# A change to a kernel

A Trainium2 kernel in raw Bass. Each change is traced through the code before it is run; then its result is given, and at the end why.

## The inputs

From the reference program:

~~~python
D_MODEL = 1024
BATCH = 1
SEQ = 256
DEPTH = 1
ATTN_HEADS = 8
HEAD_DIM = 64
ATTN_W = ATTN_HEADS * HEAD_DIM
MOBA_BLOCK = 256
MOBA_TOPK = 3
Q_CHUNK = 64
POOL_GROUPS = 4
POOL_GROUP_W = 128
POOL_W = POOL_GROUPS * POOL_GROUP_W
POOL_WINDOWS = (2, 4, 8, 16)
NUM_BUCKETS = 32
MAX_DISTANCE = 128
D_FF = 2816
CONV_W = 3
EPS = 1e-6
IN_W = 3 * ATTN_W + POOL_W + 2 * D_MODEL
DEPTH_2 = 2
N_MIXERS = 2
A_Q_HEADS = D_MODEL // HEAD_DIM
A_KV_HEADS = A_Q_HEADS // 4
A_GROUP = A_Q_HEADS // A_KV_HEADS
WINDOW = 128
B_HEADS = D_MODEL // HEAD_DIM
BLOCK = 128
REL_BUCKETS = 32
REL_MAX_DIST = 128
FORGET_BIAS_INIT = 2.0
N_A_LAYERS = (DEPTH_2 + 1) // 2
N_B_LAYERS = DEPTH_2 // 2
A_IN = (A_Q_HEADS + 2 * A_KV_HEADS) * HEAD_DIM
B_IN = 3 * B_HEADS * HEAD_DIM + B_HEADS
_drawn_inputs = setup_inputs
def setup_inputs(seed=0):
    out = dict(first_inputs(seed))
    for name, value in second_inputs(seed + 1).items():
        if name != "x":
            out[name + "_2"] = value
    return out
def setup_inputs(seed=0):
    import zlib
    import numpy as np
    out = dict(_drawn_inputs(seed))
    spreads = {}
    factors = {'ada_b': 3.575,
     'norm1_g': 8.0,
     'q_norm_g': 8.0,
     'k_norm_g': 8.0,
     'rel_bias': 8.0,
     'pool_scale': 8.0,
     'w_branch_attn': 6.409,
     'norm2_g': 8.0,
     'conv_b': 8.0,
     'norm_g_2': 7.436,
     'swa_q_g_2': 8.0,
     'swa_k_g_2': 8.0,
     'swa_sink_2': 64.0,
     'fox_b_f_2': 28.769,
     'fox_q_g_2': 8.0,
     'fox_k_g_2': 8.0}
    for name, (base, spread) in spreads.items():
        noise = np.random.default_rng([zlib.crc32(name.encode()), seed]).standard_normal(out[name].shape)
        drawn = base * np.exp(spread * noise) if base else spread * noise
        out[name] = __import__('jax').numpy.asarray(drawn.astype(out[name].dtype))
    for name, factor in factors.items():
        out[name] = (out[name] * factor).astype(out[name].dtype)
    return out
~~~

## The kernel

This version passes the check below. Parts that the changes do not touch are left out, as marked.

~~~python
from contextlib import ExitStack
import numpy as np
import concourse.bass as bass
from concourse import mybir
F32 = mybir.dt.float32
F32R = mybir.dt.float32r
BF16 = mybir.dt.bfloat16
ALU = mybir.AluOpType
ACT = mybir.ActivationFunctionType
P = 128
D = 1024
T = 256
KD = D // P
FF = 2816
HD = 64
UNIT = 2048
CW = 256
NBUF = 3
PRO_PE = [0, 2]
PRO_DVE = [1, 3, 4, 5, 6, 7]
PRO = len(PRO_PE)
FIT = FF // CW
PAIRS = (FIT - 1) // 2
EPS = 1e-6
NEG = -1e30
LOWEST = -3e38
KINDS = ["moba", "conv", "ffn", "swa", "ffn", "ffn", "fox", "ffn"]
NUNITS = {"moba": 24, "conv": 3 * FIT, "ffn": 3 * FIT, "swa": 10, "fox": 16}
N_ADA = [16, 12, 12, 12, 12, 12, 12, 0]
W0 = [sum(NUNITS[k] for k in KINDS[:s]) for s in range(len(KINDS) + 1)]
A0 = [len(PRO_DVE) + sum(N_ADA[:s]) for s in range(len(KINDS) + 1)]
FFN_NO = [sum(k in ("conv", "ffn") for k in KINDS[:s]) for s in range(len(KINDS))]
HEADS = {"moba": 8, "swa": 16, "fox": 16}
HEAD0 = [sum(HEADS.get(k, 0) for k in KINDS[:s]) for s in range(len(KINDS))]
QK_UNITS = {"moba": [0, 1, 2, 3], "swa": [0, 2, 3, 4, 5], "fox": list(range(8))}
QK0 = [sum(len(QK_UNITS.get(k, [])) for k in KINDS[:s]) for s in range(len(KINDS))]
V_UNITS = {"moba": [4, 5], "swa": [1], "fox": [8, 9, 10, 11]}
V0 = [sum(len(V_UNITS.get(k, [])) for k in KINDS[:s]) for s in range(len(KINDS))]
# ... lines 39 to 48 stand in the diff
def taken_by_dve(n):
    return n - taken_by_pe(n)
C_ADAB, C_N1, C_N2, C_NG2 = 0, 64, 72, 80
C_ADAB2, C_CONVB, C_PSCALE, C_GAIN = (128, 256), 200, 244, 248
C_CONVW = (328, 384, 428)
K_IDENT, K_HEADS, K_TRI, K_MASK, K_DUP, K_INV, K_END = 0, 128, 256, 384, 640, 896, 960
WINDOWS = (2, 4, 8, 16)
ROWS_LOADED = 23 * 16
SMALL_LOADED = 9 * 16
def at(base, i=None, per=0):
    return base if i is None else i * per + base
def build(nc, a, consts, buckets, out):
    ctx = ExitStack()
    with ctx:
        def sb(name, shape, dt=F32):
            return ctx.enter_context(nc.sbuf_tensor(name, shape, dt))
        def sem(name):
            return ctx.enter_context(nc.semaphore(name))
        raw = sb("raw", [P, NBUF, UNIT])
        hi = sb("hi", [P, NBUF, UNIT], F32R)
        lo = sb("lo", [P, NBUF, UNIT], F32R)
        ada = sb("ada", [P, 2, KD, CW])
        ada_sum = sb("ada_sum", [P, 2, CW])
        xT = sb("xT", [P, KD, T])
        h_hi = sb("h_hi", [P, KD, T], F32R)
        h_lo = sb("h_lo", [P, KD, T], F32R)
        QT = sb("QT", [P, 8, T])
        KT = sb("KT", [P, 8, T])
        V = sb("V", [P, 2, D])
# ... lines 78 to 93 left out
        c_act = sb("c_act", [P, 16])
# ... lines 95 to 107 left out
        banks = [ctx.enter_context(nc.psum_tensor(f"bank{b}", [P, 512], F32)) for b in range(8)]
        A, G, M, S = banks[0:4], banks[4:6], banks[6], banks[7]
# ... lines 110 to 127 left out
        ada_full = [sem(f"ada_full{n}") for n in range(2)]
# ... lines 129 to 140 left out
        ada_direct = sem("ada_direct")
# ... lines 142 to 176 left out
        def ada_source(s, b):
            if s == 0:
                return ada_1[:, :, 2 * D + CW * b:2 * D + CW * (b + 1)]
            l, stage = divmod(s - 1, 3)
# ... lines 181 to 185 left out
        def unit_source(s, m):
            kind = KINDS[s]
            if kind == "moba":
# ... lines 189 to 191 left out
                if m < 20:
                    w = a["w_branch_attn"][0] if m % 2 == 0 else a["w_branch_pool"][0]
                    half = (m - 16) // 2
                    return all_rows(w)[:, :, 512 * half:512 * (half + 1)], 4
                return all_rows(a["w_out"][0])[:, :, CW * (m - 20):CW * (m - 19)], KD
            if kind == "swa":
# ... lines 198 to 212 left out
        def _(sp):
# ... lines 214 to 220 left out
            def load_ada(s, b, i=None):
                old = A0[s] + b - 2
                if old in DIRECT_UNITS:
                    sp.wait_ge(ada_direct, taken_by_pe(old) + 1)
# ... lines 225 to 227 left out
                slot = (A0[s] + b) % 2
                sp.dma_start(ada[:, slot, :, :], ada_source(s, n)).then_inc(ada_full[slot], 16)
# ... lines 230 to 232 left out
            for r in range(8):
# ... lines 234 to 240 left out
                else:
# ... lines 242 to 244 left out
                    sp.dma_start(ada[:, n % 2, :, :], src).then_inc(ada_full[n % 2], 16)
            for s, kind in enumerate(KINDS):
                if kind in HEADS:
                    after = ADA_AFTER[kind]
                    b = 0
                    for m in range(NUNITS[kind]):
                        load(W0[s] + m, *unit_source(s, m))
                        while b < N_ADA[s] and (m >= 2 * b if b < 2 else after[b - 2] + NBUF <= m):
                            load_ada(s, b)
                            b += 1
                    late = list(range(b, N_ADA[s]))
                else:
# ... lines 257 to 264 left out
                    for b in range(2 if N_ADA[s] else 0):
                        load_ada(s, b)
                    with sp.Fori(0, PAIRS) as i:
                        for e in range(2):
# ... lines 269 to 272 left out
                            if N_ADA[s]:
# ... lines 274 to 282 left out
        def _(pool):
# ... lines 284 to 313 left out
        def _(act):
# ... lines 315 to 320 left out
            def split_through(s, u):
                nonlocal next_hi
                while next_hi <= W0[s] + u and next_hi < W0[-1]:
                    split_hi(next_hi)
                    next_hi += 1
# ... lines 326 to 395 left out
            def exps(s, h):
# ... lines 397 to 401 left out
                if KINDS[s] == "swa":
                    ins = nc.scalar.activation(st[:, 6:8], st[:, 6:8], ACT.Exp)
                ins.then_inc(exp_done, 1)
            def pt_copy(s, h):
# ... lines 406 to 410 left out
                if KINDS[s] != "fox":
# ... lines 412 to 427 left out
            nc.scalar.activation(c_act[:, :], S[:, 0:16], ACT.Silu).then_inc(c_done, 1)
# ... lines 429 to 444 left out
            for s, kind in enumerate(KINDS):
                base = W0[s]
                norm_stats(s)
                split_through(0, 1)
# ... lines 449 to 458 left out
                elif kind == "moba":
                    for u in range(4):
                        split_through(s, u + 2)
# ... lines 462 to 466 left out
                    split_through(s, 6)
# ... lines 468 to 471 left out
                    for t in range(HEADS[kind] + 4):
                        attention_step(s, t)
                        if t == 2:
                            split_through(s, 7)
                            v_copy(s, 1)
                        if t in (4, 6):
                            split_through(s, 8 + (t - 4) // 2)
# ... lines 479 to 481 left out
                    for r in range(8):
                        split_through(s, 10 + r)
# ... lines 484 to 487 left out
                                             ACT.Sigmoid).then_inc(sig_ready, 1)
                        if r == 5:
                            for g in range(4):
                                act.wait_ge(pw_done, g // 2 * 2 + 2)
                                nc.scalar.activation(sq[:, g, :], A[g // 2][:, T * (g % 2):T * (g % 2 + 1)], ACT.Copy,
                                                     scale=cols[:, C_PSCALE + g:C_PSCALE + g + 1]).then_inc(ps_ready, 1)
                    split_through(s, NUNITS[kind] + 1)
                elif kind == "swa":
                    split_through(s, 2)
                    q_square(s, 0)
                    split_through(s, 3)
                    q_std(s, 0)
                    v_copy(s, 0)
                    split_through(s, 4)
                    q_copy(s, 0)
                    q_square(s, 2)
                    for q, u in enumerate(QK_UNITS[kind]):
                        if u >= 3:
                            split_through(s, u + 2)
                            q_std(s, q - 1)
                            if u >= 4:
                                q_copy(s, u - 2)
                            if u == 5:
                                for n in range(2):
                                    act.wait_ge(dup_done, n + 1)
                                    nc.scalar.activation(KT[:, 4 + 2 * n:6 + 2 * n, :].rearrange("p a b -> p (a b)"),
                                                         A[2 * n][:, :], ACT.Copy).then_inc(dup_ready, 1)
                            q_square(s, u)
                    q_copy(s, 4)
                    q_std(s, 4)
                    q_copy(s, 5)
                    for t in range(HEADS[kind] + 4):
                        attention_step(s, t)
                        if t == 4:
                            split_through(s, 8)
                    split_through(s, NUNITS[kind] + 1)
                else:
                    for u in range(8):
                        split_through(s, u + 2)
                        if u:
                            q_std(s, u - 1)
                        if u >= 2:
                            q_copy(s, u - 2)
                        if u == 1:
                            act.wait_ge(fz_ready, 2)
                            nc.scalar.activation(fz[:, 2, :], fz[:, 1, :], ACT.Exp).then_inc(f_exp, 1)
                            act.wait_ge(f_exp, 1)
                            nc.scalar.activation(fz[:, 3, :], fz[:, 2, :], ACT.Ln, bias=ones[:, 0:1]).then_inc(f_ln, 1)
                        q_square(s, u)
                    split_through(s, 10)
                    q_std(s, 7)
                    q_copy(s, 6)
                    v_copy(s, 0)
                    q_copy(s, 7)
                    for t in range(HEADS[kind] + 4):
                        attention_step(s, t)
                        if t in (3, 7, 11):
                            v = (t - 3) // 4 + 1
                            split_through(s, 10 + v)
                            v_copy(s, v)
                    split_through(s, NUNITS[kind] + 1)
        @block.vector
        def _(dve):
            pool_steps = 0
            def split_lo(w, i=None):
                dve.wait_ge(hi_ready, at(w + 1, i, 6))
                nc.vector.tensor_tensor(lo[:, split_of(w), :], raw[:, raw_of(w), :],
                                        hi[:, split_of(w), :].bitcast(F32), ALU.subtract).then_inc(lo_ready, 1)
            def ada_unit(s, b, i=None):
                ada_sum_of(A0[s] + b, 0 if s == 0 else 8, i)
            def ada_sum_of(n, c, i=None):
                slot, m = n % 2, taken_by_dve(n)
                dve.wait_ge(ada_full[slot], at(16 * (n // 2 + 1), i, 16))
                if m >= 2:
                    dve.wait_ge(ada_used, at(m - 1, i, 2))
                acc = ada_sum[:, m % 2, :]
                nc.vector.tensor_scalar(acc, ada[:, slot, 0, :], c_act[:, c:c + 1], None, ALU.mult).then_inc(ada_step, 1)
                for k in range(1, KD):
                    dve.wait_ge(ada_step, at(7 * m + k, i, 14))
                    nc.vector.scalar_tensor_tensor(acc, in0=ada[:, slot, k, :], scalar=c_act[:, c + k:c + k + 1],
                                                   in1=acc, op0=ALU.mult, op1=ALU.add
                                                   ).then_inc(ada_step if k < KD - 1 else ada_ready, 1)
            next_lo = 0
            def split_through(s, u):
                nonlocal next_lo
                while next_lo <= W0[s] + u:
                    split_lo(next_lo)
                    for b, m in enumerate(ADA_AFTER[KINDS[s]]):
                        if m == next_lo - W0[s] and b not in DIRECT[KINDS[s]]:
                            ada_unit(s, b)
                    next_lo += 1
            def mod_columns(s):
                par = s % 2
                if s == 0:
                    dve.wait_ge(pro_done, PRO)
                    dve.wait_ge(ada_used, len(PRO_DVE))
                    nc.vector.tensor_tensor(modc[:, 0, 0:16], M[:, 0:16], cols[:, 0:16], ALU.add).then_inc(mod_ready, 1)
                    dve.wait_ge(mod_ready, 1)
                    gain = C_N1
                elif s == 1:
                    dve.wait_ge(ada_used, taken_by_dve(A0[1]))
                    dve.wait_ge(ada_direct, taken_by_pe(A0[1]))
                    nc.vector.tensor_tensor(gate0[:, :], M[:, 0:8], cols[:, 16:24], ALU.add)
                    nc.vector.tensor_tensor(modc[:, 1, :], M[:, 8:32], cols[:, 24:48], ALU.add).then_inc(mod_ready, 1)
                    dve.wait_ge(mod_ready, 3)
                    gain = C_N2
                else:
                    l, stage = divmod(s - 2, 3)
                    first = C_ADAB2[l] + 24 * stage
                    dve.wait_ge(ada_used, taken_by_dve(A0[s]))
                    dve.wait_ge(ada_direct, taken_by_pe(A0[s]))
                    nc.vector.tensor_tensor(modc[:, par, :], M[:, 0:24], cols[:, first:first + 24], ALU.add).then_inc(mod_ready, 1)
# ... lines 600 to 625 left out
            def ffn_step(s, j, i=None):
# ... lines 627 to 629 left out
                if KINDS[s] == "conv":
                    def taps(q0):
                        dve.wait_ge(cv_ready, at(4 * j + q0 + 2, i, 8))
                        for back, c0, ready in ((1, C_CONVW[1], tap_done), (2, C_CONVW[0], conv_done)):
                            for q in (q0, q0 + 1):
                                tile = 2 * j + q % 2 + (FF // P) * (q // 2)
                                col = cols[:, c0 + tile:c0 + tile + 1] if i is None else cols[:, bass.ds(i * 4 + c0 + tile, 1)]
# ... lines 637 to 662 left out
                if N_ADA[s]:
# ... lines 664 to 670 left out
            def q_norm(s, u):
# ... lines 672 to 674 left out
                is_q, n = {"moba": (u < 2, u % 2), "swa": (u >= 2, u - 2 if u >= 2 else 0),
                           "fox": (u % 2 == 0, u // 2)}[kind]
                gain = C_GAIN + {"moba": 0, "swa": 2, "fox": 4}[kind] + (0 if is_q else 1)
# ... lines 678 to 680 left out
                if is_q and kind != "fox":
# ... lines 682 to 684 left out
            def max_of(s, h):
# ... lines 686 to 690 left out
                if kind == "fox":
# ... lines 692 to 700 left out
                least = sink[:, h:h + 1] if kind == "swa" else LOWEST
# ... lines 702 to 709 left out
                if kind == "swa":
# ... lines 711 to 714 left out
            def normalise(s, h):
# ... lines 716 to 718 left out
                if KINDS[s] == "swa":
# ... lines 720 to 722 left out
                dve.wait_ge(den_ready, n + 1 + (h + 1 if KINDS[s] == "swa" else 16 if KINDS[s] == "fox" else 0))
# ... lines 724 to 738 left out
            def out_units(s):
                kind = KINDS[s]
                for o in range(4):
                    u = OUT_UNITS[kind] + o
                    split_through(s, u + 1)
# ... lines 744 to 746 left out
                split_through(s, NUNITS[kind] + 1)
# ... lines 748 to 752 left out
            def pool_branch(g):
# ... lines 754 to 757 left out
                while shift < w:
# ... lines 759 to 768 left out
            def merge(half, splits):
                base = W0[0]
                flat = lambda ap: ap.rearrange("p a b -> p (a b)")
                pair = (2 * half, 2 * half + 1)
                ma = lambda n: work[:, 1024 * (n % 2):1024 * (n % 2) + 512]
                mb = lambda n: work[:, 1024 * (n % 2) + 512:1024 * (n % 2 + 1)]
                dve.wait_ge(unit_done, base + 17 + 2 * half)
                if half:
# ... lines 777 to 780 left out
                split_through(0, splits)
                dve.wait_ge(unit_done, base + 18 + 2 * half)
# ... lines 783 to 819 left out
            dve.wait_ge(f_hi_done, 1)
            nc.vector.tensor_tensor(f_lo[:, :, :], f_w[:, :, :], f_hi[:, :, :].bitcast(F32), ALU.subtract).then_inc(f_lo_done, 1)
            for s, kind in enumerate(KINDS):
                base = W0[s]
                norm_stats(s)
                if s == 0:
                    mod_columns(0)
                    split_through(0, 1)
                norm_apply(s)
                if kind in ("conv", "ffn"):
                    turns = PAIRS - (s == len(KINDS) - 1)
                    if N_ADA[s]:
                        ada_unit(s, 0)
                    ffn_step(s, 0)
                    with dve.Fori(0, turns) as i:
                        ffn_step(s, 1, i)
                        ffn_step(s, 2, i)
                    for j in range(1 + 2 * turns, FIT):
                        ffn_step(s, j)
                    next_lo = W0[s + 1] + 2
                    for n in range(KD):
                        if n in (0, 2, 4):
                            dve.wait_ge(acc_done, 3 * FFN_NO[s] + n // 2 + 1)
                        if n == 6:
                            dve.wait_ge(unit_done, W0[s + 1])
                        residual(s, n, A[n // 2][:, T * (n % 2):T * (n % 2 + 1)])
                elif kind == "moba":
                    for u in range(4):
                        split_through(s, u + 2)
# ... lines 849 to 859 stand in the diff
                            split_through(s, 8 + (t - 5) // 2)
                    dve.wait_ge(p_ready, 2)
                    for r in range(8):
                        split_through(s, 10 + r)
                        if r < 4:
                            pool_branch(r)
                        if r == 6:
                            pm = sq[:, :, :].rearrange("p a b -> p (a b)")
                            ph = o_hi[:, 4:8, :].rearrange("p a b -> p (a b)")
                            pl = o_lo[:, 4:8, :].rearrange("p a b -> p (a b)")
                            dve.wait_ge(ps_ready, 4)
                            nc.vector.tensor_copy(ph, pm).then_inc(phi_done, 1)
                            dve.wait_ge(phi_done, 1)
                            nc.vector.tensor_tensor(pl, pm, ph.bitcast(F32), ALU.subtract).then_inc(pool_split, 1)
                    split_through(s, 18)
                    dve.wait_ge(sig_ready, 8)
                    merge(0, 19)
                    split_through(s, 20)
                    merge(1, 21)
                    mod_columns(1)
                    out_units(s)
                elif kind == "swa":
                    for q, u in enumerate(QK_UNITS[kind]):
                        split_through(s, u + 2)
                        q_reciprocal(s, u)
                        if q:
                            q_norm(s, QK_UNITS[kind][q - 1])
                    q_norm(s, 5)
                    dve.wait_ge(bias_in, 32)
                    for t in range(HEADS[kind] + 5):
                        attention_step(s, t)
                        if t == 5:
                            split_through(s, 8)
                    out_units(s)
                else:
                    for u in range(8):
                        split_through(s, u + 2)
                        if u == 1:
                            dve.wait_ge(fl_done, 1)
                            nc.vector.tensor_tensor(fz[:, 0, :], A[0][:, 0:32], fb[:, :, :].rearrange("p a b -> p (a b)"),
                                                    ALU.add).then_inc(fz_ready, 1)
                            dve.wait_ge(fz_ready, 1)
                            nc.vector.scalar_tensor_tensor(fz[:, 1, :], in0=fz[:, 0, :], scalar=-1.0, in1=fz[:, 0, :],
                                                           op0=ALU.mult, op1=ALU.min).then_inc(fz_ready, 1)
                            dve.wait_ge(f_ln, 1)
                            nc.vector.scalar_tensor_tensor(fz[:, 4, :], in0=fz[:, 0, :], scalar=0.0, in1=fz[:, 3, :],
                                                           op0=ALU.min, op1=ALU.subtract).then_inc(lf_ready, 1)
                        if u == 3:
                            dve.wait_ge(cum_done, 1)
                            nc.vector.tensor_copy(Fq[:, :, :].rearrange("p a b -> p (a b)"), A[0][:, 64:96]).then_inc(fq_ready, 1)
                        if u == 5:
                            dve.wait_ge(ft_done, 1)
                            nc.vector.tensor_scalar(nFT[:, :], A[0][0:16, 128:128 + T], -1.0, None, ALU.mult).then_inc(nft_ready, 1)
                        q_reciprocal(s, u)
                        if u:
                            q_norm(s, u - 1)
                    split_through(s, 10)
                    q_norm(s, 7)
                    dve.wait_ge(bias_in, 48)
                    for t in range(HEADS[kind] + 5):
                        attention_step(s, t)
                        if t in (4, 8, 12):
                            split_through(s, 11 + (t - 4) // 4)
                    out_units(s)
                if s + 1 < len(KINDS) and s > 0:
                    mod_columns(s + 1)
            for b in range(4):
                dve.wait_ge(y_turned, b + 1)
                nc.vector.tensor_copy(V[:, b // 2, 512 * (b % 2):512 * (b % 2 + 1)], (G[0], G[1], M, S)[b][:, :]).then_inc(y_ready, 1)
        @block.tensor
        def _(pe):
            mm = nc.tensor.matmul
            def product(outp, wh, wl, xh, xl, start, stop):
                mm(outp, wh, xh, start=start, stop=False, skip_group_check=True)
                mm(outp, wh, xl, start=False, stop=False, skip_group_check=True)
                return mm(outp, wl, xh, start=False, stop=stop, skip_group_check=True)
            def unit_of(w, tiles):
                s = split_of(w)
                cut = lambda ap: ap[:, s, :].rearrange("p (k n) -> p k n", k=tiles)
                return cut(hi), cut(lo)
            def half(w, bank, n, xh=h_hi, xl=h_lo, last=True):
                if n == 0:
                    pe.wait_ge(lo_ready, w + 1)
                wh, wl = unit_of(w, KD)
                for k in range(KD):
                    ins = product(bank[:, T * n:T * (n + 1)], wh[:, k, P * n:P * (n + 1)], wl[:, k, P * n:P * (n + 1)],
                                  xh[:, k, :], xl[:, k, :], k == 0, k == KD - 1)
                if n == 1:
                    ins.then_inc(unit_done, 1)
            def unit(w, bank, i=None, **kw):
                pe.wait_ge(lo_ready, at(w + 1, i, 6))
                wh, wl = unit_of(w, KD)
                for n in range(2):
                    for k in range(KD):
                        ins = product(bank[:, T * n:T * (n + 1)], wh[:, k, P * n:P * (n + 1)],
                                      wl[:, k, P * n:P * (n + 1)], h_hi[:, k, :], h_lo[:, k, :], k == 0, k == KD - 1)
                ins.then_inc(unit_done, 1)
            def first_unit(s, bank):
                w = W0[s]
                pe.wait_ge(lo_ready, w + 1)
                wh, wl = unit_of(w, KD)
                for k in range(KD):
                    pe.wait_ge(h_ready, KD * s + k + 1)
                    for n in range(2):
                        ins = product(bank[:, T * n:T * (n + 1)], wh[:, k, P * n:P * (n + 1)],
                                      wl[:, k, P * n:P * (n + 1)], h_hi[:, k, :], h_lo[:, k, :],
                                      k == 0 and n == 0, k == KD - 1)
                ins.then_inc(unit_done, 1)
            def v_half(w, bank, n):
                if n == 0:
                    pe.wait_ge(lo_ready, w + 1)
                wh, wl = unit_of(w, KD)
                for k in range(KD):
                    ins = product(bank[:, CW * n:CW * (n + 1)], h_hi[:, k, P * n:P * (n + 1)],
                                  h_lo[:, k, P * n:P * (n + 1)], wh[:, k, :], wl[:, k, :], k == 0, k == KD - 1)
                if n == 1:
                    ins.then_inc(unit_done, 1)
            def ada_reduce(s, b, i=None):
                if b == 0:
# ... lines 979 to 989 stand in the diff
                        ins = mm(M[:, col + c:col + c + 1], w[:, k, P * c:P * (c + 1)], c_act[:, c0 + k:c0 + k + 1],
                                 start=k == 0, stop=k == KD - 1)
                return ins
            def sum_partitions(n, col, i=None):
                m = taken_by_dve(n)
                pe.wait_ge(ada_ready, at(m + 1, i, 2))
                for c in range(2):
                    dst = M[:, col + c:col + c + 1] if i is None else M[:, bass.ds(i * 4 + col + c, 1)]
                    ins = mm(dst, ada_sum[:, m % 2, P * c:P * (c + 1)], ones[:, 0:1], start=True, stop=True)
                ins.then_inc(ada_used, 1)
            def norm(s):
                for k in range(KD):
                    pe.wait_ge(sq_ready, KD * s + k + 1)
                    ins = mm(S[:, 0:T], ones[:, :], sq[:, k % 4, :], start=k == 0, stop=k == KD - 1)
                    if k < KD - 1:
                        ins.then_inc(sq_used, 1)
                ins.then_inc(stats_done, 1)
            def down(w, step, order, i=None):
                pe.wait_ge(lo_ready, at(w + 1, i, 6))
                wh, wl = unit_of(w, 2)
                last = order == "tiles first"
                for n, k in ([(n, k) for n in range(KD) for k in range(2)] if last else
                             [(n, k) for k in range(2) for n in range(KD)]):
                    ins = product(A[n // 2][:, T * (n % 2):T * (n % 2 + 1)], wh[:, k, P * n:P * (n + 1)],
                                  wl[:, k, P * n:P * (n + 1)], hid_hi[:, step % 2, k, :], hid_lo[:, step % 2, k, :],
                                  False, last and k == 1)
                    if last and k == 1 and n in (1, 3, 5):
                        ins.then_inc(acc_done, 1)
                ins.then_inc(unit_done, 1)
            def ffn(s):
                base, f, conv = W0[s], FFN_NO[s], KINDS[s] == "conv"
                for b in range(4):
                    mm(A[b][:, :], zeros[:, 0:P], zeros[:, :], start=True, stop=False, skip_group_check=True)
                first_unit(s, G[0])
                unit(base + 1, G[1])
                if N_ADA[s]:
                    ada_reduce(s, 0)
                with pe.Fori(0, PAIRS) as i:
                    for e in range(2):
# ... lines 1029 to 1038 left out
                        if N_ADA[s]:
                            ada_reduce(s, j, i)
# ... lines 1041 to 1044 left out
            def q_sums(s, u):
# ... lines 1046 to 1049 left out
                for n in range(4):
                    ins = mm(A[1][:, 2 * n:2 * n + 2], sq[:, 2 * (q % 2) + n // 2, P * (n % 2):P * (n % 2 + 1)], head_cols,
                             start=True, stop=True)
                ins.then_inc(qs_done, 1)
            def q_broadcast(s, u):
# ... lines 1055 to 1058 left out
                for n in range(4):
                    for h in range(2):
                        ins = mm(S[HD * h:HD * (h + 1), P * n:P * (n + 1)],
                                 hstd[:, q % 2, 2 * n + h:2 * n + h + 1].to_broadcast([P, HD]), ident, start=True, stop=True)
                ins.then_inc(qb_done, 1)
            def logits(s, h):
# ... lines 1065 to 1069 left out
                k = (KT[row:row + HD, 4 + h // 4, :] if KINDS[s] == "swa" else KT[row:row + HD, h // 2, :])
                mm(L[:, 0:P], q[:, 0:P], k[:, 0:P], start=True, stop=True)
                mm(L[:, P:384], q[:, P:T], k, start=True, stop=True).then_inc(qk_done, 1)
            def turn(s, h):
                n = HEAD0[s] + h
                pe.wait_ge(nm_done, n + 1)
                if n:
                    pe.wait_ge(ptc_done, n)
                for c in range(3):
                    ins = nc.tensor.transpose(A[2][:, P * c:P * (c + 1)], P_of[n % 3][:, P * c:P * (c + 1)], ident)
                ins.then_inc(tr_done, 1)
            def values(s, h):
                n = HEAD0[s] + h
                pair = n // 2
                pe.wait_ge(ptc_done, n + 1)
                if h % 2 == 0 and pair >= 2:
                    pe.wait_ge(olo_done, pair - 1)
                v = h // 4 if KINDS[s] == "swa" else h
                if (KINDS[s] == "swa" and h == 0) or (KINDS[s] != "swa" and h % 4 == 0):
                    pe.wait_ge(v_ready, V0[s] + v // 4 + 1)
                row = HD * (h % 2)
                Z, pt = (A[3], S)[pair % 2], PT_of[n % 2]
                mm(Z[row:row + HD, 0:T], V[:, 0, HD * v:HD * (v + 1)], pt[:, 0:T], start=True, stop=False,
                   skip_group_check=True)
                mm(Z[row:row + HD, P:T], V[:, 1, HD * v:HD * (v + 1)], pt[:, T:384], start=False, stop=True,
                   skip_group_check=True).then_inc(pv_done, 1)
            def attention_step(s, t):
                nh = HEADS[KINDS[s]]
                if t < nh:
                    logits(s, t)
                if 0 <= t - 2 < nh:
# ... lines 1101 to 1109 stand in the diff
                kind = KINDS[s]
                qk = QK_UNITS[kind]
                reduces(s, u)
                if u - 4 in qk:
                    pe.wait_ge(qk_ready, QK0[s] + qk.index(u - 4) + 1)
                if kind == "swa" and u == 5:
                    pe.wait_ge(v_ready, V0[s] + 1)
                do = v_half if u in V_UNITS[kind] else half
                do(W0[s] + u, bank_of(s, u), 0)
                if u - 2 in qk:
                    q_broadcast(s, u - 2)
                if u - 1 in qk:
                    q_sums(s, u - 1)
                do(W0[s] + u, bank_of(s, u), 1)
            def out_units(s, xh, xl):
                kind = KINDS[s]
                for o in range(4):
                    u = OUT_UNITS[kind] + o
                    reduces(s, u)
                    if o >= 2:
                        pe.wait_ge(x_ready, KD * (s + 1) + 2 * (o - 1))
                    half(W0[s] + u, G[o % 2], 0, xh, xl)
                    half(W0[s] + u, G[o % 2], 1, xh, xl)
                reduces(s, NUNITS[kind] + 1)
            def direct(n):
                r = PRO_PE[n]
                pe.wait_ge(raw_full[n], 16)
                times_c(raw[:, n, :].rearrange("p (k n) -> p k n", k=KD), 2 * r, 0).then_inc(pro_done, 1)
            def pro_reduce(n):
# ... lines 1139 to 1158 left out
            for n in range(2):
                heads = (8, 16)[n]
                mm(G[n][0:heads, 0:384], rel[0:33, 8 * n:8 * n + heads], tables[:, 384 * n:384 * (n + 1)],
# ... lines 1162 to 1164 left out
            direct(1)
            for n in range(2, len(PRO_DVE)):
                pro_reduce(n)
            for s, kind in enumerate(KINDS):
                base = W0[s]
                if s:
                    norm(s)
                if kind in ("conv", "ffn"):
                    ffn(s)
                    if N_ADA[s]:
                        ada_reduce(s, 11)
                elif kind == "moba":
                    first_unit(s, G[0])
                    for u in range(1, 5):
                        q_unit(s, u)
                    q_broadcast(s, 3)
                    for t in range(HEADS[kind] + 3):
                        if t == 0:
                            pe.wait_ge(qk_ready, QK0[s] + 4)
                        attention_step(s, t)
                        if t < 6:
                            u = 5 + t // 2
                            if t % 2 == 0:
                                reduces(s, u)
                            if u == 5:
                                v_half(base + u, G[u % 2], t % 2)
                            else:
                                if t == 2:
                                    pe.wait_ge(v_ready, V0[s] + 1)
# ... lines 1194 to 1201 stand in the diff
                            pe.wait_ge(p_ready, r + 1)
                        else:
                            pe.wait_ge(sig_ready, r - 1)
                        half(base + 8 + r, G[r % 2], 0)
                        half(base + 8 + r, G[r % 2], 1)
                        if r == 5:
                            pe.wait_ge(pool_ready, 4)
                            for g in range(4):
                                mm(A[g // 2][:, T * (g % 2):T * (g % 2 + 1)], pool_w[:, g, :],
                                   std[:, g // 2, T * (g % 2):T * (g % 2 + 1)], start=True, stop=True).then_inc(pw_done, 1)
                    pe.wait_ge(pool_split, 1)
                    for m in range(4):
                        u = 16 + m
                        reduces(s, u)
                        if m >= 2:
                            pe.wait_ge((merge_a, merge_b)[m % 2], 2)
                        pe.wait_ge(lo_ready, base + u + 1)
                        wh, wl = unit_of(base + u, 4)
                        x0 = 4 * (m % 2)
                        for n in range(4):
                            for k in range(4):
                                ins = product(A[2 * (m % 2) + n // 2][:, T * (n % 2):T * (n % 2 + 1)],
                                              wh[:, k, P * n:P * (n + 1)], wl[:, k, P * n:P * (n + 1)],
                                              o_hi[:, x0 + k, :], o_lo[:, x0 + k, :], k == 0, k == 3)
                        ins.then_inc(unit_done, 1)
                    reduces(s, 21)
                    pe.wait_ge(merged, 4)
                    out_units(s, h_hi, h_lo)
                elif kind == "swa":
                    first_unit(s, G[0])
                    for u in range(1, 6):
                        if u == 5:
                            pe.wait_ge(qk_ready, QK0[s] + 2)
                            for g in range(4):
                                dup = kon[:, K_DUP + P * (g % 2):K_DUP + P * (g % 2 + 1)]
                                ins = mm(A[g // 2 * 2][:, T * (g % 2):T * (g % 2 + 1)], dup, KT[:, g // 2, :], start=True, stop=True)
                                if g % 2:
                                    ins.then_inc(dup_done, 1)
                        q_unit(s, u)
                    q_broadcast(s, 4)
                    q_sums(s, 5)
                    q_broadcast(s, 5)
                    pe.wait_ge(dup_ready, 2)
# ... lines 1245 to 1253 stand in the diff
                    first_unit(s, G[0])
                    pe.wait_ge(f_lo_done, 1)
                    for t in range(2):
                        for k in range(KD):
                            ins = product(A[0][:, 16 * t:16 * (t + 1)], h_hi[:, k, P * t:P * (t + 1)],
                                          h_lo[:, k, P * t:P * (t + 1)], f_hi[:, k, :], f_lo[:, k, :], k == 0, k == KD - 1)
                    ins.then_inc(fl_done, 1)
                    for u in range(1, 9):
                        if u == 4:
                            pe.wait_ge(lf_ready, 1)
                            lf = fz[:, 4, :]
                            mm(A[0][:, 64:80], tri, lf[:, 0:16], start=True, stop=True)
                            mm(A[0][:, 80:96], ones[:, :], lf[:, 0:16], start=True, stop=False)
                            mm(A[0][:, 80:96], tri, lf[:, 16:32], start=False, stop=True).then_inc(cum_done, 1)
                        if u == 6:
                            pe.wait_ge(fq_ready, 1)
                            for t in range(2):
                                ins = nc.tensor.transpose(A[0][0:16, P * (t + 1):P * (t + 2)], Fq[:, t, :], ident)
                            ins.then_inc(ft_done, 1)
                        q_unit(s, u)
                    q_broadcast(s, 7)
                    pe.wait_ge(qk_ready, QK0[s] + 8)
                    for t in range(HEADS[kind] + 3):
                        attention_step(s, t)
                        if t in (1, 2, 5, 6, 9, 10):
                            u = 9 + t // 4
                            n = (t - 1) % 4
                            if n == 0:
                                reduces(s, u)
# ... lines 1283 to 1290 stand in the diff
                pe.wait_ge(x_ready, KD * len(KINDS) + 4 * (b % 2) + 4)
                for k in range(4):
                    ins = nc.tensor.transpose((G[0], G[1], M, S)[b][:, P * k:P * (k + 1)],
                                              xT[:, 4 * (b % 2) + k, P * (b // 2):P * (b // 2 + 1)], ident)
                ins.then_inc(y_turned, 1)
def constants():
    k = np.zeros((P, K_END), np.float32)
    i, j = np.arange(P)[:, None], np.arange(P)[None, :]
    k[:, K_IDENT:K_IDENT + P] = i == j
    k[:, K_HEADS:K_HEADS + 2] = i // HD == np.arange(2)[None, :]
    k[:, K_TRI:K_TRI + P] = i <= j
    k[:, K_MASK + P:K_MASK + 2 * P] = np.where(j <= i, 0.0, NEG)
    for h in range(2):
        k[:, K_DUP + P * h:K_DUP + P * (h + 1)] = i == j % HD + HD * h
    for g, w in enumerate(WINDOWS):
        k[:, K_INV + 16 * g:K_INV + 16 * (g + 1)] = 1.0 / np.minimum(np.arange(16) + 1, w)
    return k
def bucket_tables():
    t = np.zeros((33, 2, 384), np.float32)
    for n, window in enumerate((T, P)):
        for x in range(384):
            d = T - 1 - x
            if not 0 <= d < window:
                t[32, n, x] = NEG
            elif d < 16:
                t[d, n, x] = 1.0
            else:
                t[min(16 + int(np.log(d / 16) / np.log(128 / 16) * 16), 31), n, x] = 1.0
    return t.reshape(33, 768)
def kernel(**inputs):
# ... lines 1321 to 1332 left out
~~~

## The check

Each version is built for the chip and then run in the instruction-level simulator with its race detector on. The run must end, and the outputs must be finite and agree with the reference within bounds. A version can fail by a data race, a semaphore race, a deadlock, NaN or inf, wrong values, a read of memory that it has not written, or a refusal by the build. The simulator fills memory that was never written with NaN and refuses most reads of bytes that still belong to an earlier tile.

## Change 1, to the kernel above

~~~diff
--- before.py
+++ after.py
@@ -39,10 +39,15 @@
 OUT_UNITS = {"moba": 20, "swa": 6, "fox": 12}
 ADA_AFTER = {
     "moba": [1, 2, 3, 4, 5, 6, 7, 8, 9, 10, 11, 12, 13, 14, 15, 20],
-    "swa": [2, 3, 4, 5, 6, 6, 6, 6, 6, 6, 9, 10],
-    "fox": [2, 4, 5, 6, 7, 8, 9, 10, 11, 12, 13, 14],
+    "swa": [2, 3, 4, 5, 6, 6, 6, 6, 8, 9, 9, 10],
+    "fox": [2, 4, 5, 6, 7, 8, 9, 9, 9, 13, 14, 15],
 }
-DIRECT = {"moba": [4, 5, 6, 7, 8, 15], "swa": [4, 5, 6, 7, 8, 9], "fox": [6, 7, 8, 9]}
+DIRECT = {"moba": [6, 7, 8, 15], "swa": [4, 5, 6, 7], "fox": [6, 7, 8]}
+QUARTERS = {
+    "moba": [4, 5, 6, 6, 7, 7, 8, 8, 9, 9, 10, 10],
+    "swa": list(range(1, 17)),
+    "fox": [3, 4, 7, 8, 11, 12, 13, 14, 15, 16, 17, 18],
+}
 DIRECT_UNITS = [A0[s] + b for s, kind in enumerate(KINDS) for b in DIRECT.get(kind, [])]
 def taken_by_pe(n):
     return sum(m < n for m in DIRECT_UNITS)
@@ -849,11 +854,13 @@
                         q_reciprocal(s, u)
                         if u:
                             q_norm(s, u - 1)
-                    split_through(s, 6)
+                    split_through(s, 5)
                     q_norm(s, 3)
                     dve.wait_ge(bias_in, 16)
                     for t in range(HEADS[kind] + 5):
                         attention_step(s, t)
+                        if t == 1:
+                            split_through(s, 6)
                         if t == 3:
                             split_through(s, 7)
                         if t in (5, 7):
@@ -979,11 +986,22 @@
                     pe.wait_ge(mod_ready, 2 * s + 2)
                 n = A0[s] + b
                 if n in DIRECT_UNITS:
-                    slot = n % 2
-                    pe.wait_ge(ada_full[slot], 16 * (n // 2 + 1))
-                    times_c(ada[:, slot, :, :], 2 * b, 0 if s == 0 else 8).then_inc(ada_direct, 1)
+                    for quarter in range(4):
+                        direct_quarter(s, b, quarter)
                 else:
                     sum_partitions(n, 2 * b, i)
+            def direct_quarter(s, b, quarter):
+                n = A0[s] + b
+                slot = n % 2
+                if quarter == 0:
+                    pe.wait_ge(ada_full[slot], 16 * (n // 2 + 1))
+                c, half = divmod(quarter, 2)
+                c0 = 0 if s == 0 else 8
+                for k in range(4 * half, 4 * half + 4):
+                    ins = mm(M[:, 2 * b + c:2 * b + c + 1], ada[:, slot, k, P * c:P * (c + 1)], c_act[:, c0 + k:c0 + k + 1],
+                             start=k == 0, stop=k == KD - 1, skip_group_check=True)
+                if quarter == 3:
+                    ins.then_inc(ada_direct, 1)
             def times_c(w, col, c0):
                 for c in range(2):
                     for k in range(KD):
@@ -1101,9 +1119,16 @@
                     turn(s, t - 2)
                 if 0 <= t - 3 < nh:
                     values(s, t - 3)
+                for _ in range(QUARTERS[KINDS[s]].count(t)):
+                    direct_quarter(s, reduced[s], quarters[s] % 4)
+                    quarters[s] += 1
+                    if quarters[s] % 4 == 0:
+                        reduced[s] += 1
             reduced = [0] * len(KINDS)
+            quarters = [0] * len(KINDS)
             def reduces(s, u):
-                while reduced[s] < N_ADA[s] and ADA_AFTER[KINDS[s]][reduced[s]] <= u:
+                while (reduced[s] < N_ADA[s] and ADA_AFTER[KINDS[s]][reduced[s]] <= u
+                       and (reduced[s] not in DIRECT[KINDS[s]] or u > 20)):
                     ada_reduce(s, reduced[s])
                     reduced[s] += 1
             def q_unit(s, u):
@@ -1194,8 +1219,6 @@
                                 if t == 4:
                                     pe.wait_ge(v_ready, V0[s] + 2)
                                 half(base + u, G[u % 2], t % 2)
-                        if t in (6, 8):
-                            reduces(s, 8 + (t - 6) // 2)
                     for r in range(8):
                         reduces(s, 8 + r)
                         if r < 2:
@@ -1245,9 +1268,6 @@
                     pe.wait_ge(qk_ready, QK0[s] + 5)
                     for t in range(HEADS[kind] + 3):
                         attention_step(s, t)
-                        if t in (2, 4, 7, 9, 12, 14):
-                            ada_reduce(s, reduced[s])
-                            reduced[s] += 1
                     pe.wait_ge(olo_done, (HEAD0[s] + HEADS[kind]) // 2)
                     out_units(s, o_hi, o_lo)
                 else:
@@ -1283,8 +1303,6 @@
                                 if u > 9:
                                     pe.wait_ge(v_ready, V0[s] + u - 9)
                             v_half(base + u, G[u % 2], n)
-                        if t == 14:
-                            reduces(s, 12)
                     pe.wait_ge(olo_done, (HEAD0[s] + HEADS[kind]) // 2)
                     out_units(s, o_hi, o_lo)
             for b in range(4):
~~~

### Trace

1. The diff, hunk by hunk.
- Hunk 1: new `ADA_AFTER` for swa and fox. `DIRECT` shrinks: moba gives up b=4,5, swa b=8,9, fox b=9. New table `QUARTERS` of attention steps.
- Hunk 2 (DVE, moba): split 6 moves from before attention to t == 1.
- Hunk 3 (PE): a direct unit becomes four `direct_quarter` calls into bank M, `ada_direct` rising on the last one.
- Hunk 4 (PE): `attention_step` issues quarters; `reduces` skips direct units unless u > 20.
- Hunks 5 to 7: the old reduce calls inside the moba, swa and fox attention loops go.

2. Numbering. `A0` is 6, 22, 34, 46, 58, 70, 82, 94 for s = 0..7. swa is s=3, with ada units 46..57. fox is s=6, with 82..93.

3. Do the moba quarters match `reduced`? In `q_unit` for u=1..4, b=0..3 are reduced (after 1..4). At t=0 `reduces(5)` takes b=4, and at t=2 `reduces(6)` takes b=5. At t=4 the first quarter finds `reduced` = 6, which is direct. The list [4,5,6,6,7,7,8,8,9,9,10,10] ends b=6 at t=6, b=7 at t=8 and b=8 at t=10. The loop runs t=0..10, so all twelve are issued. Then `reduces(8 + r)` takes b=9 (after 10) at r=2. b=15 waits for `reduces(s, 21)`, where u > 20 holds. The counts agree.

4. A group split over steps: can another `start=True` in bank M clear its bits between halves? The Trainium skill's PSUM page says a first matmul clears the bits of the whole 2 KiB bank in the quadrants written. Quarter 0 (column 12, k=0..3) is at t=4 and quarter 1 (k=4..7) at t=5. Between them, `reduces(7)` at t=4 meets b=6, which is in `DIRECT`, so it stops. `values` uses A[3] or S, `turn` uses A[2], and the unit halves use G. The bank of L in `logits` is on a line left out. Quarter 2 clears bits only after column c=0 is finished, and data stays. Among printed lines nothing intrudes.

5. moba DVE. b=4 now runs after split 5: m=10, needing `ada_used` >= 9, which PE gives by b=2 in `q_unit(3)`. b=5 runs after split 6 at t=1: m=11, needing `ada_used` >= 10, given by b=3 in `q_unit(4)`. PE needs unit 6 and b=5 at t=2, after its own logits of t=0 and 1 have gone out. DVE reaches the split after step 1, so no cycle shows on the printed lines.

6. moba loads. `load_ada(8)` follows load 10 and waits for direct b=6, done at PE t=6. `load_ada(9)` follows load 11 and waits for b=7, at t=8. `load_ada(10)` follows load 12 and waits for b=8, at t=10. DVE wants b=9 only after split 10, at r=0, past its attention loop. Nothing in the attention loop depends on those loads, so moba proceeds.

7. swa on PE. `q_unit` for u=1..5 reduces b=0..3 (after 2,3,4,5), so `reduced` = 4 at the loop. `QUARTERS` t=1..16 gives b=4 at t=1..4, b=5 at 5..8, b=6 at 9..12 and b=7 at 13..16. The loop runs t=0..18. `out_units` later takes b=8 at u=8, b=9 and 10 at u=9, and b=11 at u=11. PE's counts agree.

8. swa on DVE. The QK loop splits through `u + 2` with u=5, that is 7. In attention the unchanged lines are `if t == 5: split_through(s, 8)`. In `split_through`, after `split_lo` for unit 8, each b with `ADA_AFTER` equal to 8 and not in `DIRECT` is run. The new list has 8 at b=8, and b=8 has left `DIRECT`. So DVE calls `ada_unit(3, 8)` right after its `attention_step(s, 5)`. In the old list no entry was 8, and b=8 belonged to PE.

9. What does that call wait for? n = 46 + 8 = 54, slot 0: `dve.wait_ge(ada_full[slot], 16 * (n // 2 + 1))` is 16·28 = 448. Slot 0 receives units 0, 2, ..., 54, which is 28 loads of 16 each, so the value 448 needs the load of unit 54 itself.

10. When does SP issue it? `load_ada(3, 8)` computes old = 46 + 8 - 2 = 52, that is b=6, still in `DIRECT`. So `sp.wait_ge(ada_direct, taken_by_pe(old) + 1)` stands before it. `taken_by_pe(52)` counts moba's 4 plus swa b=4,5, giving 6; the wait is for 7. The increments are moba 4, b=4 the fifth, b=5 the sixth, b=6 the seventh. The seventh comes only with quarter 3 of b=6, at PE t=12.

11. Can PE reach t=12 while DVE stands after its step 5? At t=12 PE first issues `logits(s, 12)`, then `turn(s, 10)`, whose `pe.wait_ge(nm_done, n + 1)` needs head 10. The increment of `nm_done` is on a line left out, but the heads' maxima (`max_of`) and `normalise` are DVE functions called from `attention_step`. DVE steps 6 to 10 lie behind the blocked `ada_unit`. Head 10's logits are not even issued until PE t=10, so DVE's step 5 cannot have covered them. DVE's queue is strict FIFO, so none of that work can pass the wait.

12. The cycle: DVE after t=5 waits for load 54; SP waits for `ada_direct` = 7; PE's t=12 waits for head 10; head 10 waits for DVE. Could quarters for b=6 come earlier by another path? `reduces` refuses direct units for u <= 20, and hunk 6 removes the old calls. No path remains.

13. fox briefly. DVE splits unit 13 at t=12 and then runs b=9 (after 13). Its load waits for direct b=7, whose quarters fall at t=11..14. PE t=14 needs `turn` of head 12. That may stall too, depending on the hidden lag of `normalise`; it comes later than swa.

14. Weighing. The moba stage traces cleanly and its split groups in bank M see no intruding start on printed lines. The swa stage closes a four-way wait on every schedule, before any output is written. The forecast is a deadlock.

Verdict before the run: it deadlocks (chance of passing: 4 in 100).

### Result

The version deadlocked.

~~~text
DeadlockException: Deadlock detected!
simulate(): machine quiescent with 10 timeline(s) still parked — deadlock:
  Core 0: SP waits for PE, PE waits for DVE, DVE waits for SP.
  The program has branches, so an instruction said to be still to come may never run.
  Core 0: SP is stuck at I-376 (DMACopy, kernel.py:234): ada_direct (Sem131) is 5 and must be >= 6. PE I-8173 (Matmult, kernel.py:1001) would add 1, but comes 22 instructions after I-8147, where PE is stuck; 5 more instructions would add to it.
  Core 0: PE is stuck at I-8147 (EventSemaphore, just before kernel.py:1097): nm_done (Sem179) is 13 and must be >= 14. DVE I-3650 (TensorScalarPtr, kernel.py:730) would add 1, but comes 19 instructions after I-3620, where DVE is stuck; 26 more instructions would add to it.
  Core 0: DVE is stuck at I-3620 (EventSemaphore, just before kernel.py:569): ada_full0 (Sem103) is 432 and must be >= 448. SP I-378 (DMACopy, kernel.py:234) would add 16, but comes 1 instruction after I-376, where SP is stuck; 11 more instructions would add to it.
  Core 0: ACT is stuck at I-1486 (Activation, kernel.py:405): am_done (Sem176) is 14 and must be >= 15. DVE I-3643 (TensorScalarPtr, kernel.py:718) would add 1, but comes 15 instructions after I-3620, where DVE is stuck; 25 more instructions would add to it.
  Core 0: PL is stuck at I-746 
~~~

## Trying a fix

Steps 8 to 12 hold: DVE needs `ada_full0` 448; SP stands one load earlier (`ada_direct` 5, needs 6, quarter t=8); PE needs `nm_done` 14 (head 5, t=7). Swa b=8 must follow split 9. Fox's b=9 moves likewise, and its loads must follow unit 13. PL's line is cut.

~~~diff
--- before.py
+++ after.py
@@ -40,6 +40,6 @@
 ADA_AFTER = {
     "moba": [1, 2, 3, 4, 5, 6, 7, 8, 9, 10, 11, 12, 13, 14, 15, 20],
-    "swa": [2, 3, 4, 5, 6, 6, 6, 6, 8, 9, 9, 10],
-    "fox": [2, 4, 5, 6, 7, 8, 9, 9, 9, 13, 14, 15],
+    "swa": [2, 3, 4, 5, 6, 6, 6, 6, 9, 9, 9, 10],
+    "fox": [2, 4, 5, 6, 7, 8, 9, 10, 10, 14, 14, 15],
 }
 DIRECT = {"moba": [6, 7, 8, 15], "swa": [4, 5, 6, 7], "fox": [6, 7, 8]}
~~~

DVE runs swa b=8 after split 9, in `out_units`. Fox entries 10, 10 move the loads of b=9 and b=10 behind unit 13, which ACT splits at t=11 while b=7 ends at t=14; entry 14 keeps b=9 out of DVE's attention loop. Swa b=10 and 11 and fox b=11 remain in `late`, whose use stands on left-out lines. That is the main risk; a pass is likelier than not. Chance of passing: 77 in 100.

The patched version passed the check.

The pass confirms that the two `ADA_AFTER` rows build and clear the stall, and that the left-out use of `late`, which the forecast could only guess at, copes. It was not run on a chip. The patch cures the fault and keeps every quarter, but DVE's swa b=8 and fox b=9 no longer overlap attention. The fox row was not tested alone. "Steps 8 to 12 hold" is too wide: step 12 names the wrong stops.

## Why change 1 failed

A buffer slot that PE's later steps free may not be awaited by an engine that still has work to do for those steps. The rule comes from the code's semaphore waits. Before the change no swa entry was 8 and b=8 was direct, so DVE took no swa unit inside attention. These waits can never be met, so a chip would hang too (not run).

Fox had a later stall of the same kind, by the code (not run). The change set the entries of b=7 and b=8 to 9, so loads b=9 and b=10 preceded weight load 13. They wait for direct b=7 and b=8, ending at PE t=14 and t=18, while ACT splits 13 at t=11. The old entries, 10 and 11, put both loads behind unit 13.

The trace in hindsight. Steps 8 to 10 decided it: b=8 becomes a DVE unit at split 8, and its load hangs on PE's quarters. Step 12 misplaces the stop: "SP waits for `ada_direct` = 7; PE's t=12 waits for head 10". SP stops one load earlier, at unit 53, needing 6, and PE stops at t=7 on head 5. The 7 is correct for load 54, which is never reached. Step 14's "four-way wait" is a circle of three engines in the message: SP, PE and DVE. Step 6's "Nothing in the attention loop depends on those loads" is also false: the first quarter of moba b=8, at PE t=9, waits for load b=8. Of PE's quarters that load needs only those of direct b=6, done at t=6, so moba still proceeds.

The doubt about the hidden lag of `nm_done` is settled: 13 after DVE step 5 means heads 0 to 4 of swa. Steps 4 and 11 rested partly on left-out lines. Step 13's fox stall is real by the code (not run), though weight load 13 is blocked as well; the patched version no longer has it.

To carry over. When work is spread over later loop steps and its completion frees a buffer slot, trace the loading queue in order, including earlier loads, and check that no engine must wait for the load into that slot, or for one queued behind it, before it has done the work that the freeing step needs.
